# A change to a kernel

A Trainium2 kernel in raw Bass for eight cores. Each change is traced through the code before it is run; then its result is given, and at the end why.

## The inputs

From the reference program:

~~~python
D_MODEL = 1024
BATCH = 8
SEQ = 4096
DEPTH = 1
N_META = 16
SWA_HEADS = 8
SWA_KV_HEADS = 2
SWA_HEAD_DIM = 64
SWA_WIDTH = SWA_HEADS * SWA_HEAD_DIM
SWA_KV_WIDTH = SWA_KV_HEADS * SWA_HEAD_DIM
WINDOW = 128
GLA_HEADS = 4
GLA_WIDTH = D_MODEL - SWA_WIDTH
GLA_V_DIM = GLA_WIDTH // GLA_HEADS
GLA_K_DIM = GLA_V_DIM // 2
GLA_K_WIDTH = GLA_HEADS * GLA_K_DIM
GLA_GATE_RANK = 16
GLA_TAU = 16.0
GLA_CHUNK = 64
D_FF = ((8 * D_MODEL + 3 * 256 - 1) // (3 * 256)) * 256
LN_EPS = 1e-5
RMS_EPS = 1e-6
ALPHA = (2.0 * DEPTH) ** 0.25
BETA = (8.0 * DEPTH) ** -0.25
IN_SPLITS = (SWA_WIDTH, SWA_KV_WIDTH, SWA_KV_WIDTH,
             GLA_K_WIDTH, GLA_K_WIDTH, GLA_WIDTH,
             GLA_WIDTH, GLA_GATE_RANK)
D_IN = int(sum(IN_SPLITS))
NEG_INF = -1e30
def setup_inputs(seed: int = 0) -> dict:
    key = jax.random.key(seed)
    ks = jax.random.split(key, 20)
    f32 = jnp.float32
    nrm = lambda k, shape, s: jax.random.normal(k, shape, dtype=f32) * s
    col_scale = np.ones((D_IN,), dtype=np.float32)
    off = np.concatenate([[0], np.cumsum(IN_SPLITS)])
    col_scale[off[2]:off[3]] = BETA
    col_scale[off[5]:off[6]] = BETA
    return {
        "x": nrm(ks[0], (BATCH, SEQ, D_MODEL), 1.0),
        "meta_tokens": nrm(ks[1], (N_META, D_MODEL), 1.0),
        "ln_in_g": 1.0 + nrm(ks[2], (D_MODEL,), 0.02),
        "ln_in_b": nrm(ks[3], (D_MODEL,), 0.02),
        "w_in": nrm(ks[4], (DEPTH, D_MODEL, D_IN), D_MODEL ** -0.5) * jnp.asarray(col_scale),
        "b_in": nrm(ks[5], (DEPTH, D_IN), 0.02),
        "w_gate_lr2": nrm(ks[6], (DEPTH, GLA_GATE_RANK, GLA_K_WIDTH), GLA_GATE_RANK ** -0.5),
        "b_gate_lr2": nrm(ks[7], (DEPTH, GLA_K_WIDTH), 0.1),
        "attn_sinks": nrm(ks[8], (DEPTH, SWA_HEADS), 0.5),
        "gla_norm_g": 1.0 + nrm(ks[9], (DEPTH, GLA_V_DIM), 0.02),
        "w_out": nrm(ks[10], (DEPTH, D_MODEL, D_MODEL), BETA * D_MODEL ** -0.5),
        "ln1_g": 1.0 + nrm(ks[11], (DEPTH, D_MODEL), 0.02),
        "ln1_b": nrm(ks[12], (DEPTH, D_MODEL), 0.02),
        "w_ffn_gate": nrm(ks[13], (DEPTH, D_MODEL, D_FF), D_MODEL ** -0.5),
        "w_ffn_up": nrm(ks[14], (DEPTH, D_MODEL, D_FF), D_MODEL ** -0.5),
        "w_ffn_down": nrm(ks[15], (DEPTH, D_FF, D_MODEL), BETA * D_FF ** -0.5),
        "ln2_g": 1.0 + nrm(ks[16], (DEPTH, D_MODEL), 0.02),
        "ln2_b": nrm(ks[17], (DEPTH, D_MODEL), 0.02),
    }
~~~

## The kernel

This version passes the check below. Parts that the changes do not touch are left out, as marked.

~~~python
import numpy as np
from contextlib import ExitStack
import ml_dtypes
import concourse.bass as bass
import concourse.mybir as mybir
from concourse.bass_utils import run_bass_kernel_spmd
F32 = mybir.dt.float32
BF16 = mybir.dt.bfloat16
AF = mybir.ActivationFunctionType
ALU = mybir.AluOpType
D = 1024
NM = 16
DFF = 2816
NFC = DFF // 128
# ... lines 15 to 17 left out
TB = 512
LN8 = float(np.log(0.125))
NS = 5
NWI, NWD = 9, 11
C_TRI, C_Q, C_K, C_QG, C_KG, C_GLR, C_GN, C_SINK, C_NH, C_EPS = 0, 128, 136, 138, 140, 142, 143, 144, 152, 156
NC32 = 160
B_ID, B_CUR, B_PREV, B_ONE, B_ONEM = 0, 128, 256, 384, 448
NC16 = 512
V_GLA, V_SWA, V_R = 0, 512, 640
def host_consts():
    bf = ml_dtypes.bfloat16
    j = np.arange(128)[:, None]
    i = np.arange(128)[None, :]
    c = {}
    c16 = np.zeros((128, NC16), np.float32)
    c16[:, B_ID:B_ID + 128] = np.eye(128)
    c16[:, B_CUR:B_CUR + 128] = j <= i
    c16[:, B_PREV:B_PREV + 128] = j > i
    c16[:, B_ONE:B_ONE + 64] = 1.0
    c16[0:16, B_ONEM:B_ONEM + 64] = 1.0
    c16[32, B_ONEM:B_ONEM + 64] = 1.0
# ... lines 39 to 59 stand in the diff
    s = [(("k", b, 0), 1.8), (("vs", b, 0), 2.0), (("gl", b, 0), 1.8), (("q", b, 0), 1.8), (("q", b, 1), 1.8)]
    s += [(("lg", b, 0), 1.0), (("lg", b, 1), 1.0), (("sp", b, 0), 0.0), (("q", b, 2), 1.8), (("q", b, 3), 1.8)]
    s += [(("cu", b, 0), 1.0), (("cu", b, 1), 1.0)]
    s += [(("qg", b, 0), 1.8), (("qg", b, 1), 1.8), (("kg", b, 0), 1.8), (("kg", b, 1), 1.8)]
    s += [(("vg", b, 0), 3.6), (("vg", b, 1), 3.6), (("rg", b, 0), 3.6), (("rg", b, 1), 3.6)]
# ... lines 65 to 77 stand in the diff
    d = [[dn[n]] if dn else [] for n in range(22)]
    n0 = lambda kind, j: [(kind, b + 1, j)] if nxt else []
    s = [("c1", b, 0), ("c1", b, 1)] + d[0] + [("ot", b, 3)] + d[1] + d[2] + [("op", b, 3), ("n1", b, 3)]
    s += d[3] + [("t1", b, 0)] + d[4] + [("m1", b, 3), ("c1", b, 2)] + d[5] + [("t1", b, 1)] + n0("ln", 0) + d[6] + d[7]
    s += [("c1", b, 3), ("t1", b, 2)] + n0("m0", 0) + d[8] + d[9] + n0("c0", 0) + [("t1", b, 3)] + d[10] + n0("ln", 1)
    s += d[11] + n0("t0", 0) + d[12] + n0("m0", 1) + d[13] + n0("c0", 1) + n0("ln", 2) + d[14] + n0("t0", 1)
    s += d[15] + n0("m0", 2) + n0("ln", 3) + d[16] + n0("c0", 2) + d[17] + n0("m0", 3) + d[18] + n0("t0", 2)
    s += d[19] + n0("c0", 3) + d[20] + d[21] + n0("t0", 3)
    return s
def first_order(nblk):
    casts = [("cf", 0, i) for i in range(NFC + NWD)]
    e = lambda *kinds: [(k[:2], 0, int(k[2:])) for k in kinds]
# ... lines 90 to 106 stand in the diff
def spread(order, casts):
    out, n, need = [], 0, {("gu", i): ("cf", 0, i) for i in range(NFC)}
    need.update({("wd", i): ("cf", 0, NFC + i) for i in range(NWD)})
    for step in order:
        kind, b, i = step
        if kind in ("gg", "gp", "dn"):
            c = need[CHUNK[kind](i)]
            while c in casts:
# ... lines 115 to 121 stand in the diff
    order, casts = first_order(nblk)
    for b in range(nblk):
        if b == 1:
            order = spread(order, casts)
# ... lines 126 to 128 left out
        if b + 1 == nblk:
# ... lines 130 to 145 left out
        total, at, most = sum(w for _, w in front), 0.0, early
        for n, (step, w) in enumerate(front):
# ... lines 148 to 169 left out
    for step in order:
        kind, b, i = step
        if kind in CHUNK:
# ... lines 173 to 183 left out
    for step in order:
        kind, b, i = step
        k = NBANK.get(kind, 0)
        if kind in NBANK_META and b == 0 and (kind not in ("lg", "cu", "kg") or i == 1) and (kind != "rg" or i == 0):
# ... lines 188 to 195 left out
        self.engine, self.met = engine, {}
    def wait_ge(self, s, v):
        if v > self.met.get(s.name, 0):
            self.engine.wait_ge(s, v)
            self.met[s.name] = v
def build(nblk):
    S = nblk * TB
    nc = bass.Bass("TRN2", target_bir_lowering=False, dynamic_dma_scratch_size=4096)
    di = lambda n, s, d=F32: nc.dram_tensor(n, s, d, kind="ExternalInput").ap()
    x = di("x", [S, D])
    meta = di("meta_tokens", [NM, D])
    lnv = di("lnv", [6, D])
    w_in = di("w_in", [NWI, 128, 2048])
    w_glr = di("w_glr", [128, 128])
    c32 = di("c32", [128, NC32])
    btok = di("btok", [1152])
    wg2 = di("wg2", [32, 256])
    w_out = di("w_out", [2, 128, 4096])
# ... lines 214 to 222 stand in the diff
    wd_s = nc.dram_tensor("wd_s", [NWD, 128, 2048], BF16).ap()
    order = step_order(nblk)
    wnum, wchunks, wlast = weight_plan(order)
    banks = bank_plan(order)
    lnn = numbered(order, ("ml", "ln", "n1", "n2"))
    htn = numbered(order, ("c0", "c1"))
    for step, n in numbered(order, ("t0", "t1")).items():
# ... lines 230 to 232 left out
    with ExitStack() as es:
        sb = lambda n, s, d: es.enter_context(nc.sbuf_tensor(n, s, d))
        WS = [sb(f"WS{i}", [128, 2048], BF16) for i in range(NS)]
        W_OUT = sb("W_OUT", [128, 8, D], BF16)
        WGL = sb("WGL", [128, 8, 16], BF16)
        LNC = sb("LNC", [128, 6, D], F32)
        BTOK = sb("BTOK", [128, 1152], F32)
        C32 = sb("C32", [128, NC32], F32)
        C16 = sb("C16", [128, NC16], BF16)
        WG2 = sb("WG2", [32, 256], F32)
        TOK = [sb(f"TOK{i}", [128, D], F32) for i in range(12)]
        HB = [sb(f"HB{i}", [128, D], BF16) for i in range(2)]
# ... lines 245 to 260 stand in the diff
        G32 = sb("G32", [128, 4, TB], F32)
        EBL = sb("EBL", [128, 2, 2, 4], F32)
        QTZ = sb("QTZ", [128, 4, TB], BF16)
        KTT = sb("KTT", [128, 2, TB], BF16)
        VG = sb("VG", [128, 4, TB], BF16)
# ... lines 266 to 275 left out
        PB = [es.enter_context(nc.psum_tensor(f"PB{i}", [128, 512], F32)) for i in range(8)]
# ... lines 277 to 281 left out
        WOF = TOK[8:12]
# ... lines 283 to 289 left out
        IDB = C16[:, B_ID:B_ID + 128]
        TRI = C32[:, C_TRI:C_TRI + 128]
        MCUR = C16[:, B_CUR:B_CUR + 128]
# ... lines 293 to 300 stand in the diff
        m_cast = [sem(f"m_cast{i}") for i in range(6)]
        m_wc = [sem(f"m_wc{i}") for i in range(NWI)]
        m_wb = [sem(f"m_wb{i}") for i in range(NWI)]
        m_meta = sem("m_meta")
        (p_meta, p_ht, p_k, p_vs, p_gl, p_lg, p_cu, p_q, p_qg, p_kg, p_vg, p_rg, p_kt, p_a, p_o, p_u, p_ot, p_op,
         p_sc, p_pv, p_gu, p_dn, p_dt) = (sem(n) for n in (
            "p_meta", "p_ht", "p_k", "p_vs", "p_gl", "p_lg", "p_cu", "p_q", "p_qg", "p_kg", "p_vg", "p_rg", "p_kt", "p_a",
            "p_o", "p_u", "p_ot", "p_op", "p_sc", "p_pv", "p_gu", "p_dn", "p_dt"))
        (a_set, a_meta, a_hb, a_ht, a_kp, a_k, a_glr, a_ge, a_sp, a_cu, a_q, a_tg, a_kh, a_sq, a_ot, a_pt, a_ptm, a_sg) = (
# ... lines 310 to 319 stand in the diff
        @block.sync
        def _(sp):
            on = Waits(sp)
            def load_weights(n):
# ... lines 324 to 352 left out
                sp.dma_start(out=WS[n % NS][:], in_=src).then_inc(m_ws[n % NS], 16)
            loaded, kept = NS, 0
            for step in order:
                kind, b, i = step
                if kind == "set":
                    sp.dma_start(out=XM, in_=meta).then_inc(m_meta, 16)
                    sp.dma_start(out=C32[:], in_=c32).then_inc(m_c32, 16)
                    sp.dma_start(out=C16[:], in_=c16).then_inc(m_c16, 16)
                    sp.dma_start(out=LNC[:, 0, :], in_=lnv[0].partition_broadcast(128)).then_inc(m_ln0, 16)
                    sp.dma_start(out=LNC[:, 1, :], in_=lnv[1].partition_broadcast(128)).then_inc(m_ln0, 16)
# ... lines 363 to 374 stand in the diff
                        on.wait_ge(a_set, 7)
                    t = 4 * b + i
                    sp.dma_start(out=TOK[s][:], in_=x[t * 128:(t + 1) * 128, :]).then_inc(m_x[s], 16)
                elif kind in CHUNK and b == 0 and CHUNK[kind](i) == ("wi", kept):
                    c = kept
# ... lines 380 to 390 stand in the diff
            for s in range(12):
                on.wait_ge(m_out[s], 16 * ((nblk - 1 - s // 4) // 3 + 1))
        @block.gpsimd
        def _(pool):
# ... lines 395 to 399 left out
            def cast_in(c):
                pool.dma_start(out=WS[c][:] if c < NS else WX[c - NS], in_=w_in[c]).then_inc(m_wc[c], 16)
            for step in order:
# ... lines 403 to 413 stand in the diff
                    else:
                        cast(i, wd_s[i - NFC], w_fd[i - NFC])
                elif kind in ("ml", "ln", "n1", "n2"):
                    n = lnn[step]
                    L = LNS[n % 4][0:16] if kind == "ml" else LNS[n % 4]
                    on.wait_ge(m_c32, 16)
                    on.wait_ge(d_lv, n + 1)
                    pool.tensor_tensor(out=L[:, 14:15], in0=L[:, 14:15], in1=C32[0:L.shape[0], C_NH:C_NH + 1],
                                       op=ALU.pow).then_inc(g_rs, 1)
# ... lines 423 to 442 stand in the diff
                                       op=ALU.add).then_inc(g_se, 1)
                    on.wait_ge(g_se, T + 1)
                    pool.tensor_tensor(out=SS[:, T % 2, :], in0=SS[:, T % 2, :], in1=C32[:, C_NH:C_NH + 4],
                                       op=ALU.pow).then_inc(g_ss, 1)
        @block.tensor
        def _(pe):
# ... lines 449 to 455 left out
            def weights(step):
                kind, b, i = step
                if (b,) + CHUNK[kind](i) not in wnum:
                    c = CHUNK[kind](i)[1]
                    on.wait_ge(m_wc[c], 16)
                    return WX[c - NS]
                n = wslot(step)
                if n < NS:
                    on.wait_ge(m_wc[n], 16)
# ... lines 465 to 472 left out
            for step in order:
# ... lines 474 to 479 left out
                if kind == "lo":
                    on.wait_ge(m_c16, 16)
# ... lines 482 to 487 left out
                elif kind in ("t0", "t1"):
                    n = htn[("c" + kind[1], b, i)]
                    on.wait_ge(m_c16, 16)
# ... lines 491 to 606 left out
                elif kind == "o":
                    on.wait_ge(d_vg, 4 * b + 4)
                    on.wait_ge(d_am, T + 1)
                    on.wait_ge(d_sbf, T + 1)
# ... lines 611 to 624 left out
                elif kind == "ot":
                    on.wait_ge(d_ost, 2 * T + 2)
                    on.wait_ge(d_og, T + 1)
# ... lines 628 to 634 left out
                elif kind == "op":
                    on.wait_ge(m_wout, 16)
                    on.wait_ge(a_set, 7)
                    on.wait_ge(a_ot, T + 1)
                    for hf in range(2):
                        o = bank(bk[hf], d_h1, 2 * T + hf + 1)
                        mm_group(o[:, :], [(OT[i % 2][:, kk, :], W_OUT[:, kk, hf * 512:(hf + 1) * 512])
                                           for kk in range(8)]).then_inc(p_op, 1)
                elif kind == "sc":
                    n, j, k = 8 * b + i, i // 2, i % 2
                    t = 4 * b + j
                    qv = QST[:, 4 * k:4 * k + 4, j * 128:(j + 1) * 128]
                    n0 = 2 * n - min(n, 2)
                    on.wait_ge(m_aug, 48)
                    on.wait_ge(a_q, 8 * b + 8)
# ... lines 650 to 668 stand in the diff
                    on.wait_ge(d_set, NDSET)
# ... lines 670 to 678 stand in the diff
                    n = b * NFC + i
                    W = weights(step)
                    on.wait_ge(a_ht, htn[("c1", b, 3)] + 1)
                    o = bank(4 + 2 * (i % 2), d_sg, n + 1)
                    mm_group(o[:, :], [(W[:, kk * 128:(kk + 1) * 128], HT1[:, kk, :]) for kk in range(8)]).then_inc(p_gu, 1)
                elif kind == "gp":
                    n = b * NFC + i
                    W = weights(step)
                    o = bank(5 + 2 * (i % 2), d_at, n + 1)
                    mm_group(o[:, :], [(W[:, 1024 + kk * 128:1024 + (kk + 1) * 128], HT1[:, kk, :]) for kk in range(8)]).then_inc(p_gu, 1)
                elif kind == "dn":
# ... lines 690 to 694 left out
                    on.wait_ge(d_at, b * NFC + 2 * s + 2)
# ... lines 696 to 713 left out
        def _(act):
            on = Waits(act)
            for step in order:
# ... lines 717 to 719 left out
                if kind == "lo":
# ... lines 721 to 726 left out
                    on.wait_ge(m_c32, 16)
# ... lines 728 to 742 left out
                elif kind == "k":
# ... lines 744 to 752 left out
                    if b == 0:
                        on.wait_ge(p_meta, 2)
                        for k in range(2):
                            rows = slice(64 * k, 64 * k + 64)
                            act.activation(out=KMT[0:64, k, :, :], in_=PB[bk[1]][rows, 0:16].unsqueeze(1)
                                           .broadcast_to([64, 32, 16]), func=AF.Identity, bias=bias(C_K + k, rows),
                                           scale=1.0).then_inc(a_meta, 1)
                elif kind == "gl":
# ... lines 761 to 763 left out
                    act.activation(out=GLR[0:16, :], in_=PB[bk[0]][0:16, :], func=AF.Identity, bias=bias(C_GLR, slice(0, 16)),
                                   scale=1.0).then_inc(a_glr, 1)
                    if b == 0:
                        on.wait_ge(p_meta, 4)
                        act.activation(out=GLRM[0:16, :], in_=PB[bk[1]][0:16, 0:16], func=AF.Identity,
                                       bias=bias(C_GLR, slice(0, 16)), scale=1.0).then_inc(a_meta, 1)
                elif kind == "lg":
# ... lines 771 to 773 left out
                    act.activation(out=GE[:, 2 * i:2 * i + 2, :], in_=PB[bk[0]][:, :].rearrange("p (j c) -> p j c", j=2),
                                   func=AF.Exp, scale=-1.0).then_inc(a_ge, 1)
                    if b == 0 and i == 1:
                        on.wait_ge(p_meta, 5)
                        act.activation(out=GEM, in_=PB[bk[1]][0:16, 0:256], func=AF.Exp, scale=-1.0).then_inc(a_meta, 1)
# ... lines 779 to 784 left out
                elif kind == "cu":
                    on.wait_ge(p_cu, 2 * b + i + 1)
                    on.wait_ge(a_cu, 2 * b)
                    on.wait_ge(d_og, 4 * b)
                    if b > 0:
                        on.wait_ge(d_sbf, 4 * b + 1)
                    src = PB[bk[0]]
                    act.activation(out=EBL[:, b % 2, i, :], in_=src[:].rearrange("p (j c) -> p j c", j=4)[:, :, 127], func=AF.Exp)
                    act.activation(out=EB1[:, i, :], in_=src[:, :], func=AF.Exp, bias=LN8, scale=1.0)
                    act.activation(out=EB2[:, i, :], in_=src[:, :], func=AF.Exp, scale=-1.0).then_inc(a_cu, 1)
                    if b == 0 and i == 1:
                        on.wait_ge(p_meta, 6)
                        v = PB[bk[1]][:, 0:32].rearrange("p (k t) -> p k t", k=2)
                        act.activation(out=EB2M, in_=v, func=AF.Exp, scale=-1.0).then_inc(a_meta, 1)
                        act.activation(out=EBL[:, 1, :, 3], in_=v[:, :, 15], func=AF.Exp).then_inc(a_meta, 1)
                elif kind == "kg" and b == 0 and i == 1:
# ... lines 801 to 806 stand in the diff
                    for r in range(2):
                        rows = slice(64 * r, 64 * r + 64)
                        act.activation(out=QST[0:64, 2 * i + r, :], in_=PB[bk[0]][rows, :], func=AF.Identity,
                                       bias=bias(C_Q + 2 * i + r, rows), scale=0.125).then_inc(a_q, 1)
                elif kind == "rg":
                    for m in range(2):
                        n = 4 * b + 2 * i + m
                        on.wait_ge(d_r, n + 1)
# ... lines 815 to 820 stand in the diff
                elif kind == "o":
                    on.wait_ge(p_o, T + 1)
                    on.wait_ge(d_og, T - 1)
                    on.wait_ge(a_sq, T)
                    for h in range(4):
                        ins = act.activation(out=SQJ[:, h * 128:(h + 1) * 128], in_=PB[bk[0]][:, h * 128:(h + 1) * 128], func=AF.Square,
# ... lines 827 to 839 stand in the diff
                elif kind == "sc":
                    n, k = 8 * b + i, i % 2
# ... lines 842 to 860 stand in the diff
            def norm_first(n, t, L, gain):
                P = t.shape[0]
# ... lines 863 to 868 left out
                dve.tensor_scalar(out=L[:, 14:15], in0=L[:, 13:14], scalar1=LN_EPS, scalar2=None, op0=ALU.add).then_inc(d_lv, 1)
                dve.scalar_tensor_tensor(out=t, in0=t, scalar=L[:, 12:13], in1=LNC[0:P, gain, :], op0=ALU.subtract,
                                         op1=ALU.mult).then_inc(d_lt, 1)
            def norm_last(n, t, L, gain):
                P = t.shape[0]
                on.wait_ge(g_rs, n + 1)
                on.wait_ge(d_lt, n + 1)
                dve.scalar_tensor_tensor(out=t, in0=t, scalar=L[:, 14:15], in1=LNC[0:P, gain + 1, :], op0=ALU.mult,
                                         op1=ALU.add).then_inc(d_lo, 1)
            for step in order:
# ... lines 879 to 881 left out
                if kind == "set":
# ... lines 883 to 889 left out
                    dve.memset(VS[:, :, :, 64:65], 1.0).then_inc(d_set, 1)
                    dve.memset(QTZ[:], 0.0)
                elif kind == "ml":
                    on.wait_ge(m_meta, 16)
                    on.wait_ge(m_ln0, 32)
# ... lines 895 to 898 left out
                elif kind == "gl" and b == 0:
                    on.wait_ge(d_set, 4)
                    on.wait_ge(a_set, 2)
                    on.wait_ge(m_c16, 16)
                    for h in range(8):
                        k, g = h // 4, h % 4
                        ins = dve.tensor_scalar(out=PTM[32:33, k, g * 128:(g + 1) * 128].rearrange("p (a c) -> p a c", a=2), in0=C16[32:33, B_ONE:B_ONE + 64].unsqueeze(1)
                                                .broadcast_to([1, 2, 64]), scalar1=C32[32:33, C_SINK + h:C_SINK + h + 1],
                                                scalar2=None, op0=ALU.mult)
                    ins.then_inc(d_set, 1)
                elif kind in ("ln", "n1", "n2"):
                    s = tok(b, i)
                    if kind == "ln":
# ... lines 912 to 920 stand in the diff
                    n = lnn[({"m0": "ln", "m1": "n1", "m2": "n2"}[kind], b, i)]
                    norm_last(n, TOK[tok(b, i)][:], LNS[n % 4], {"m0": 0, "m1": 2, "m2": 4}[kind])
                elif kind == "vs":
                    on.wait_ge(p_vs, b + 1)
                    on.wait_ge(m_btok, 16)
                    if b > 0:
                        on.wait_ge(d_vs, b)
                        dve.tensor_copy(out=VS[:, 0, :, 0:64], in_=VS[:, 4, :, 0:64]).then_inc(d_vp, 1)
# ... lines 929 to 935 left out
                    if b == 0:
                        on.wait_ge(p_meta, 3)
                        on.wait_ge(d_set, 1)
                        dve.tensor_tensor(out=VM[0:16, :, 0:64], in0=PB[bk[1]][0:16, 0:128].rearrange("p (k d) -> p k d", k=2),
                                          in1=BTOK[0:16, V_SWA:V_SWA + 128].rearrange("p (k d) -> p k d", k=2),
                                          op=ALU.add).then_inc(d_meta, 1)
# ... lines 942 to 949 left out
                elif kind == "kg":
                    on.wait_ge(p_kg, 2 * b + i + 1)
                    on.wait_ge(a_cu, 2 * b + i + 1)
                    dve.scalar_tensor_tensor(out=KTT[:, i, :], in0=PB[bk[0]][:, :], scalar=bias(C_KG + i), in1=EB2[:, i, :],
                                             op0=ALU.add, op1=ALU.mult).then_inc(d_kg, 1)
# ... lines 955 to 961 left out
                elif kind == "vg":
                    for m in range(2):
                        on.wait_ge(p_vg, 4 * b + 2 * i + m + 1)
                        on.wait_ge(m_btok, 16)
# ... lines 966 to 973 left out
                elif kind == "rg":
                    on.wait_ge(d_qg, 2 * b + 2)
                    on.wait_ge(d_kg, 2 * b + 2)
                    on.wait_ge(d_og, 4 * b)
                    for m in range(2):
# ... lines 979 to 981 left out
                        dve.tensor_tensor(out=G32[:, 2 * m:2 * m + 2, i * 256:(i + 1) * 256],
                                          in0=PB[bk[m]][:, :].rearrange("p (j c) -> p j c", j=2),
                                          in1=BTOK[:, c:c + 256].unsqueeze(1).broadcast_to([128, 2, 256]), op=ALU.add).then_inc(d_r, 1)
                    if b == 0 and i == 0:
                        on.wait_ge(p_meta, 11)
                        on.wait_ge(a_meta, 9)
                        dve.tensor_copy(out=U[:], in_=PB[bk[2]][:, 0:256].rearrange("p (k c) -> p k c", k=2)).then_inc(d_meta, 1)
# ... lines 989 to 991 left out
                        ins.then_inc(d_sbf, 1)
                    for m in range(2):
# ... lines 994 to 996 left out
                        dve.scalar_tensor_tensor(out=v, in0=TH[m], scalar=1.0, in1=v, op0=ALU.add, op1=ALU.mult).then_inc(d_rg, 1)
                elif kind == "am":
                    on.wait_ge(p_a, T + 1)
                    on.wait_ge(m_c16, 16)
                    dve.tensor_tensor(out=AM[:], in0=PB[bk[0]][:].rearrange("p (h c) -> p h c", h=4),
                                      in1=MCUR.unsqueeze(1).broadcast_to([128, 4, 128]), op=ALU.mult).then_inc(d_am, 1)
                elif kind == "o":
                    on.wait_ge(p_u, T + 1)
                    on.wait_ge(a_cu, 2 * b + 2)
                    on.wait_ge(d_sbf, T + 1)
# ... lines 1007 to 1013 left out
                    for p in range(2):
                        ins = dve.tensor_scalar(out=SBF[:, p, :], in0=U[:, p, :], scalar1=EBL[:, b % 2, p, i:i + 1], scalar2=None,
                                                op0=ALU.mult)
                    ins.then_inc(d_sbf, 1)
                elif kind == "og":
                    on.wait_ge(g_ss, T + 1)
                    on.wait_ge(p_ot, T)
                    on.wait_ge(d_rg, 4 * b + 4)
                    obk = banks[("o", b, i)]
                    for h in range(4):
                        cs = slice(h * 128, (h + 1) * 128)
# ... lines 1025 to 1030 stand in the diff
                    on.wait_ge(p_pv, n + 1)
                    on.wait_ge(d_ost, n - 1)
                    v = pb[:, 0:260].rearrange("p (g c) -> p g c", g=4)
                    dve.reciprocal(out=RDEN[:, n % 2, :], in_=v[:, :, 64]).then_inc(d_rd, 1)
                    on.wait_ge(d_rd, n + 1)
                    on.wait_ge(p_ot, 4 * b + j - 3)
                    dve.tensor_tensor(out=OSB[:, j, k * 256:(k + 1) * 256].rearrange("p (g c) -> p g c", g=4), in0=v[:, :, 0:64],
                                      in1=RDEN[:, n % 2, :].unsqueeze(2).broadcast_to([128, 4, 64]), op=ALU.mult).then_inc(d_ost, 1)
                elif kind == "op":
                    for hf in range(2):
                        cs = slice(hf * 512, (hf + 1) * 512)
                        on.wait_ge(p_op, 2 * T + hf + 1)
                        t = TOK[tok(b, i)]
                        dve.scalar_tensor_tensor(out=t[:, cs], in0=t[:, cs], scalar=ALPHA, in1=PB[bk[hf]][:, :],
                                                 op0=ALU.mult, op1=ALU.add).then_inc(d_h1, 1)
# ... lines 1046 to 1052 stand in the diff
                    on.wait_ge(p_gu, 2 * n + 2)
# ... lines 1054 to 1060 stand in the diff
                    t = TOK[tok(b, i)]
                    dve.scalar_tensor_tensor(out=t[:, 512:1024], in0=t[:, 512:1024], scalar=ALPHA, in1=PB[i][:, :],
                                             op0=ALU.mult, op1=ALU.add).then_inc(d_hr, 1)
                elif kind == "dn" and i % 11 == 10 and not (b + 1 == nblk and i == 21):
# ... lines 1065 to 1067 left out
                    for j in range(4):
                        t = TOK[tok(b, j)]
                        on.wait_ge(d_lo, lnn[("n1", b, j)] + 1)
                        dve.scalar_tensor_tensor(out=t[:, cs], in0=t[:, cs], scalar=ALPHA, in1=PB[4 + j][:, :],
                                                 op0=ALU.mult, op1=ALU.add).then_inc(d_hr, 1)
# ... lines 1073 to 1109 left out
def kernel(**inputs):
    Bn, S, _ = np.asarray(inputs["x"]).shape
# ... lines 1112 to 1115 left out
~~~

## The check

Each version is built for the chip and then run in the instruction-level simulator with its race detector on. The run must end, and the outputs must be finite and agree with the reference within bounds. A version can fail by a data race, a semaphore race, a deadlock, NaN or inf, wrong values, a read of memory that it has not written, or a refusal by the build. The simulator fills memory that was never written with NaN and refuses most reads of bytes that still belong to an earlier tile. The race detector takes semaphore waits and drains, with what follows from them, as order. Queue order serves between TensorE's matmuls and transposes, except in the row-tile case below; on another engine it does not order a compute instruction's write after an earlier compute instruction's read, whatever the distance. It also counts as data races, when nothing orders them, two engines on one PSUM bank and 32-partition quadrant, reads included; two matmuls from different row tiles of one tiling mode into one bank and quadrant; and two Pool instructions in which different Q7 cores both read or both write the same 16 partitions, the cores being counted from each operand's start partition. A wait on an engine's compute instruction covers its earlier compute instructions. Most reads of SBUF or PSUM bytes last written under another tensor's name are refused, padding included.

## Change 1, to the kernel above

~~~diff
--- before.py
+++ after.py
@@ -39,21 +39,21 @@
     c["c16"] = c16.astype(bf)
     slopes = 2.0 ** (-8.0 * (np.arange(8) + 1) / 8.0)
     a = np.arange(128)
-    qrows = np.zeros((3, 8, TB), np.float32)
+    tile = np.arange(TB) // 128
+    qrows = np.zeros((4, 8, TB), np.float32)
     for h in range(8):
         qrows[0, h, :] = slopes[h]
         qrows[1, h, :] = -slopes[h] * np.tile(a, TB // 128)
-        qrows[2, h, :] = -128.0 * slopes[h]
+        qrows[2, h, :] = 128.0 * slopes[h]
+        qrows[3, h, :] = -128.0 * slopes[h] * (tile + 1)
     c["qrows"] = qrows.astype(bf)
-    kb = np.zeros((3, 2, 640), np.float32)
+    kb = np.ones((4, 2, 640), np.float32)
     kb[0, :, :] = np.tile(a, 5)[None, :]
-    kb[1] = 1.0
-    kb[2] = 1.0
+    kb[2, :, :] = (np.arange(640) // 128)[None, :]
     c["kbrows"] = kb.astype(bf)
-    km = np.zeros((3, 2, 32, 16), np.float32)
+    km = np.ones((4, 2, 32, 16), np.float32)
     km[0] = (np.arange(16) - 16.0)[None, None, :]
-    km[1] = 1.0
-    km[2] = np.arange(32)[None, :, None]
+    km[2] = (1.0 - 4.0 * (np.arange(32) // 4))[None, :, None]
     c["kmrows"] = km.astype(bf)
     return c
 def front_steps(b):
@@ -65,13 +65,13 @@
     return s
 def tile_steps(b, j):
     half = ("half", 0, 0)
-    s = [("sc", b, 2 * j), half, ("kt", b, j), ("am", b, j), half]
+    s = [("sc", b, 2 * j), half, ("mk", b, 2 * j), ("kt", b, j), ("am", b, j), half]
     s += [("ot", b, j - 1)] if j > 0 else []
     s += [half, ("pv", b, 2 * j), half]
     s += [("op", b, j - 1), ("n1", b, j - 1)] if j > 0 else []
-    s += [("sc", b, 2 * j + 1), half]
+    s += [("sc", b, 2 * j + 1), half, ("mk", b, 2 * j + 1), ("o", b, j), half]
     s += [("m1", b, j - 1)] if j > 0 else []
-    s += [("o", b, j), half, half, ("pv", b, 2 * j + 1), ("og", b, j), half]
+    s += [half, ("pv", b, 2 * j + 1), ("og", b, j), half]
     return s
 def end_steps(b, nblk, dn):
     nxt = b + 1 < nblk
@@ -90,17 +90,17 @@
     n0 = lambda kind, j: [(kind, 1, j)] if nblk > 1 else []
     order = [("set", 0, 0)] + e("ln0", "ln1", "m00", "c00", "ln2", "m01", "t00", "c01", "ln3", "m02", "t01", "c02", "ml0", "m03",
                                 "t02", "lo0", "c03", "t03")
-    steps = [step for step, _ in front_steps(0)][:12]
-    steps += [("xl", 1, j) for j in range(4)] if nblk > 1 else []
-    steps += e("sc0", "qg0", "qg1", "pv0", "sc1", "kg0", "kg1", "pv1", "sc2", "vg0", "pv2", "vg1", "sc3", "rg0", "pv3", "rg1")
-    steps += e("sc4", "kt0", "am0", "pv4") + n0("ln", 0) + [("sc", 0, 5), ("o", 0, 0)] + n0("m0", 0) + [("pv", 0, 5), ("og", 0, 0)]
-    steps += e("sc6", "kt1", "am1", "ot0", "pv6", "op0", "n10", "sc7") + [("o", 0, 1)] + e("m10", "pv7", "og1", "c10")
-    steps += e("kt2", "am2", "ot1", "op1", "n11", "t10") + [("o", 0, 2)] + e("m11", "og2", "c11")
-    steps += e("kt3", "am3", "ot2", "op2", "n12", "t11") + [("o", 0, 3)] + e("m12", "og3", "c12")
-    steps += e("ot3", "op3", "n13", "t12", "m13", "c13", "t13")
+    steps = [("xl", 1, j) for j in range(4)] if nblk > 1 else []
+    steps += [step for step, _ in front_steps(0)][:12]
+    steps += e("sc0", "qg0", "mk0", "sc1", "qg1", "mk1", "pv0", "sc2", "kg0", "mk2", "pv1", "sc3", "kg1", "mk3", "pv2", "sc4", "vg0")
+    steps += e("mk4", "pv3", "sc5", "vg1", "mk5", "pv4") + n0("ln", 0) + e("sc6", "rg0", "mk6", "pv5") + n0("m0", 0)
+    steps += e("sc7", "kt0", "am0", "rg1", "mk7", "pv6") + [("o", 0, 0)]
+    steps += e("kt1", "am1", "og0", "pv7", "ot0") + [("o", 0, 1)] + e("kt2", "am2", "og1", "op0", "n10", "ot1") + [("o", 0, 2)]
+    steps += e("kt3", "am3", "og2", "m10", "op1", "c10", "n11", "ot2") + [("o", 0, 3)] + e("og3", "m11", "op2", "t10", "c11", "n12")
+    steps += e("ot3", "m12", "op3", "t11", "c12", "n13", "t12", "m13", "c13", "t13")
     for n, step in enumerate(steps):
         order.append(step)
-        if n >= 8 and n % (3 if n < 24 else 4) == 0:
+        if n >= 20 and n % 5 == 0:
             order += casts[:1]
             casts = casts[1:]
     return order, casts
@@ -115,7 +115,7 @@
                 out.append(casts.pop(0))
         out.append(step)
         n += 1 if n or kind == "gg" else 0
-        if casts and n and n % 2 == 0:
+        if casts and n and n % 3 == 0:
             out.append(casts.pop(0))
     return out
 def step_order(nblk):
@@ -214,9 +214,9 @@
     w_gu = di("w_gu", [NFC, 128, 2048])
     w_fd = di("w_fd", [NWD, 128, 2048])
     c16 = di("c16", [128, NC16], BF16)
-    qrows = di("qrows", [3, 8, TB], BF16)
-    kbrows = di("kbrows", [3, 2, 640], BF16)
-    kmrows = di("kmrows", [3, 2, 32, 16], BF16)
+    qrows = di("qrows", [4, 8, TB], BF16)
+    kbrows = di("kbrows", [4, 2, 640], BF16)
+    kmrows = di("kmrows", [4, 2, 32, 16], BF16)
     out = nc.dram_tensor("out", [S, D], F32, kind="ExternalOutput").ap()
     wi_s = nc.dram_tensor("wi_s", [NWI, 128, 2048], BF16).ap()
     gu_s = nc.dram_tensor("gu_s", [NFC, 128, 2048], BF16).ap()
@@ -245,16 +245,16 @@
         HT0 = sb("HT0", [128, 8, TB], BF16)
         HMT = sb("HMT", [128, 8, 16], BF16)
         HT1 = sb("HT1", [128, 8, TB], BF16)
-        QST = sb("QST", [67, 8, TB], BF16)
-        KST = sb("KST", [67, 2, 640], BF16)
+        QST = sb("QST", [128, 8, TB], BF16)
+        KST = sb("KST", [128, 2, 640], BF16)
         VS = sb("VS", [128, 5, 2, 65], BF16)
-        KMT = sb("KMT", [67, 2, 32, 16], BF16)
+        KMT = sb("KMT", [128, 2, 32, 16], BF16)
         VM = sb("VM", [128, 2, 65], BF16)
-        PT = sb("PT", [128, 2, TB], BF16)
+        PT = [sb(f"PT{i}", [128, 2, TB], BF16) for i in range(2)]
         PTM = sb("PTM", [128, 2, TB], BF16)
         RDEN = sb("RDEN", [128, 2, 4], F32)
         AT = sb("AT", [128, NFC, TB], BF16)
-        SGF = sb("SGF", [128, TB], F32)
+        SGF = [sb(f"SGF{i}", [128, TB], F32) for i in range(2)]
         GLR = sb("GLR", [32, TB], F32)
         GLRM = sb("GLRM", [32, 16], F32)
         GE = sb("GE", [128, 4, 256], F32)
@@ -293,8 +293,8 @@
         MPREV = C16[:, B_PREV:B_PREV + 128]
         bias = lambda c, rows=slice(0, 128): C32[rows, c:c + 1]
         sem = lambda n: es.enter_context(nc.semaphore(n))
-        m_ln0, m_lnc, m_c16, m_c32, m_wg2, m_aug, m_btok, m_wgl, m_wout, m_wof = (
-            sem(n) for n in ("m_ln0", "m_lnc", "m_c16", "m_c32", "m_wg2", "m_aug", "m_btok", "m_wgl", "m_wout", "m_wof"))
+        m_ln0, m_lnc, m_c16, m_c32, m_wg2, m_aug, m_btok, m_wgl, m_wout, m_wof, m_ln2 = (
+            sem(n) for n in ("m_ln0", "m_lnc", "m_c16", "m_c32", "m_wg2", "m_aug", "m_btok", "m_wgl", "m_wout", "m_wof", "m_ln2"))
         m_x = [sem(f"m_x{i}") for i in range(12)]
         m_out = [sem(f"m_out{i}") for i in range(12)]
         m_ws = [sem(f"m_ws{i}") for i in range(NS)]
@@ -310,10 +310,10 @@
             sem(n) for n in ("a_set", "a_meta", "a_hb", "a_ht", "a_kp", "a_k", "a_glr", "a_ge", "a_sp", "a_cu", "a_q", "a_tg", "a_kh",
                              "a_sq", "a_ot", "a_pt", "a_ptm", "a_sg"))
         (d_set, d_meta, d_ls, d_lv, d_lt, d_lo, d_vp, d_vs, d_qg, d_kg, d_vg, d_r, d_rg, d_am, d_u, d_sbf, d_og, d_rd, d_ost,
-         d_h1, d_sg, d_at, d_hr) = (sem(n) for n in (
+         d_h1, d_sg, d_at, d_hr, d_pt) = (sem(n) for n in (
             "d_set", "d_meta", "d_ls", "d_lv", "d_lt", "d_lo", "d_vp", "d_vs", "d_qg", "d_kg", "d_vg", "d_r", "d_rg", "d_am", "d_u",
-            "d_sbf", "d_og", "d_rd", "d_ost", "d_h1", "d_sg", "d_at", "d_hr"))
-        g_set, g_rs, g_se, g_ss, g_pt = (sem(n) for n in ("g_set", "g_rs", "g_se", "g_ss", "g_pt"))
+            "d_sbf", "d_og", "d_rd", "d_ost", "d_h1", "d_sg", "d_at", "d_hr", "d_pt"))
+        g_set, g_rs, g_se, g_ss = (sem(n) for n in ("g_set", "g_rs", "g_se", "g_ss"))
         NDSET = 8
         ncast = lambda name, i: {"gu": 0, "wd": NFC}[name] + i
         block = es.enter_context(nc.Block())
@@ -363,12 +363,15 @@
                     for j in range(4):
                         sp.dma_start(out=TOK[j][:], in_=x[j * 128:(j + 1) * 128, :]).then_inc(m_x[j], 16)
                     sp.dma_start(out=WG2[:], in_=wg2).then_inc(m_wg2, 16)
-                    sp.dma_start(out=QST[64:67, :, :], in_=qrows).then_inc(m_aug, 16)
-                    sp.dma_start(out=KST[64:67, :, :], in_=kbrows).then_inc(m_aug, 16)
-                    sp.dma_start(out=KMT[64:67, :, :, :], in_=kmrows).then_inc(m_aug, 16)
                     sp.dma_start(out=BTOK[:], in_=btok.partition_broadcast(128)).then_inc(m_btok, 16)
+                    on.wait_ge(g_set, 3)
+                    sp.dma_start(out=QST[64:68, :, :], in_=qrows).then_inc(m_aug, 16)
+                    sp.dma_start(out=KST[64:68, :, :], in_=kbrows).then_inc(m_aug, 16)
+                    sp.dma_start(out=KMT[64:68, :, :, :], in_=kmrows).then_inc(m_aug, 16)
                 elif kind == "xl":
                     s = tok(b, i)
+                    if b == 1:
+                        on.wait_ge(m_wc[NWI - 1], 16)
                     if b >= 3:
                         on.wait_ge(m_out[s], 16 * (b // 3))
                     if b == 2:
@@ -380,11 +383,9 @@
                     on.wait_ge(m_wc[c], 16)
                     sp.dma_start(out=wi_s[c], in_=WS[c][:] if c < NS else WX[c - NS]).then_inc(m_wb[c], 16)
                     kept += 1
-                    if kept == 8:
-                        for k in range(4):
-                            sp.dma_start(out=WOF[k][:], in_=w_out[1, :, k * 1024:(k + 1) * 1024]).then_inc(m_wof, 16)
-                        for k in range(2, 6):
-                            sp.dma_start(out=LNC[:, k, :], in_=lnv[k].partition_broadcast(128)).then_inc(m_lnc, 16)
+                    if kept == NWI:
+                        for k in range(4, 6):
+                            sp.dma_start(out=LNC[:, k, :], in_=lnv[k].partition_broadcast(128)).then_inc(m_ln2, 16)
                 elif kind in CHUNK and (b,) + CHUNK[kind](i) in wnum and wslot(step) == loaded:
                     load_weights(loaded)
                     loaded += 1
@@ -403,11 +404,13 @@
                 kind, b, i = step
                 T = 4 * b + i
                 if kind == "set":
+                    pool.memset(QST[64:128, :, :], 0.0).then_inc(g_set, 1)
+                    pool.memset(KST[64:128, :, :], 0.0).then_inc(g_set, 1)
+                    pool.memset(KMT[64:128, :, :, :], 0.0).then_inc(g_set, 1)
+                    on.wait_ge(g_set, 3)
                     on.wait_ge(m_x[1], 16)
                     cast_in(0)
                     pool.dma_start(out=WGL[:].rearrange("p k n -> p (k n)"), in_=w_glr).then_inc(m_wgl, 16)
-                elif kind == "qg" and b == 0 and i == 0:
-                    pool.dma_start(out=W_OUT[:, 0:4, :].rearrange("p k n -> p (k n)"), in_=w_out[0]).then_inc(m_wout, 16)
                 elif kind == "cf":
                     if i < NFC:
                         cast(i, gu_s[i], w_gu[i])
@@ -423,20 +426,12 @@
                     if kind == "ln" and b == 0:
                         cast_in(2 * i + 1)
                         cast_in(2 * i + 2)
+                        if i == 3:
+                            pool.dma_start(out=W_OUT[:, 0:4, :].rearrange("p k n -> p (k n)"), in_=w_out[0]).then_inc(m_wout, 16)
                 elif kind == "m2":
                     s = tok(b, i)
                     on.wait_ge(d_lo, lnn[("n2", b, i)] + 1)
                     pool.dma_start(out=out[T * 128:(T + 1) * 128, :], in_=TOK[s][:]).then_inc(m_out[s], 16)
-                elif kind == "sc":
-                    n = 8 * b + i
-                    n0 = 2 * n - min(n, 2)
-                    nt = 1 if n < 2 else 2
-                    for t, m in ((0, MCUR), (1, MPREV))[:nt]:
-                        on.wait_ge(m_c16, 16)
-                        on.wait_ge(a_pt, n0 + t + 1)
-                        v = PT[:, t, :].rearrange("p (g q) -> p g q", g=4)
-                        pool.tensor_tensor(out=v, in0=v, in1=m.unsqueeze(1).broadcast_to([128, 4, 128]),
-                                           op=ALU.mult).then_inc(g_pt, 1)
                 elif kind == "og":
                     on.wait_ge(a_sq, T + 1)
                     pool.tensor_tensor(out=SS[:, T % 2, :], in0=SS[:, T % 2, :], in1=C32[:, C_EPS:C_EPS + 4],
@@ -650,19 +645,19 @@
                     on.wait_ge(a_k, 2 * b + 2)
                     on.wait_ge(a_meta, 4)
                     o = bank(bk[0], a_pt, n0 + 1)
-                    pe.matmul(o[:, :], lhsT=KST[0:66, k, 128 + 128 * j:256 + 128 * j], rhs=qv[0:66], start=True,
+                    pe.matmul(o[:, :], lhsT=KST[:, k, 128 + 128 * j:256 + 128 * j], rhs=qv, start=True,
                               stop=True).then_inc(p_sc, 1)
                     if t > 0:
                         o = bank(bk[1], a_pt, n0 + 2)
-                        pe.matmul(o[:, :], lhsT=KST[0:67, k, 128 * j:128 + 128 * j], rhs=qv[0:67], start=True,
+                        pe.matmul(o[:, :], lhsT=KST[:, k, 128 * j:128 + 128 * j], rhs=qv, start=True,
                                   stop=True).then_inc(p_sc, 1)
                     o = bank(bk[2], a_ptm, n + 1)
-                    pe.matmul(o[0:16, :], lhsT=KMT[0:67, k, t, :], rhs=qv[0:67], start=True, stop=True).then_inc(p_sc, 1)
+                    pe.matmul(o[0:16, :], lhsT=KMT[:, k, t, :], rhs=qv, start=True, stop=True).then_inc(p_sc, 1)
                 elif kind == "pv":
                     n, j, k = 8 * b + i, i // 2, i % 2
                     t = 4 * b + j
                     n0 = 2 * n - min(n, 2)
-                    on.wait_ge(g_pt, n0 + (2 if t > 0 else 1))
+                    on.wait_ge(d_pt, n + 1)
                     on.wait_ge(a_ptm, n + 1)
                     on.wait_ge(d_vs, b + 1)
                     on.wait_ge(d_meta, 1)
@@ -670,9 +665,9 @@
                     pb = bank(bk[0], d_ost, n + 1)
                     for g in range(4):
                         o, gc = pb[:, g * 65:(g + 1) * 65], slice(g * 128, (g + 1) * 128)
-                        pe.matmul(o, lhsT=PT[:, 0, gc], rhs=VS[:, j + 1, k, :], start=True, stop=False)
+                        pe.matmul(o, lhsT=PT[k][:, 0, gc], rhs=VS[:, j + 1, k, :], start=True, stop=False)
                         if t > 0:
-                            pe.matmul(o, lhsT=PT[:, 1, gc], rhs=VS[:, j, k, :], start=False, stop=False)
+                            pe.matmul(o, lhsT=PT[k][:, 1, gc], rhs=VS[:, j, k, :], start=False, stop=False)
                         ins = pe.matmul(o, lhsT=PTM[:, k, gc], rhs=VM[:, k, :], start=False, stop=True)
                     ins.then_inc(p_pv, 1)
                 elif kind == "gg":
@@ -801,6 +796,11 @@
                     on.wait_ge(p_meta, 8)
                     act.activation(out=KHM, in_=PH[bk[2]][0:16, 0:256], func=AF.Copy).then_inc(a_meta, 1)
                 elif kind == "q":
+                    if b == 0 and i == 2:
+                        for m in range(4):
+                            act.dma_start(out=WOF[m][:], in_=w_out[1, :, m * 1024:(m + 1) * 1024]).then_inc(m_wof, 16)
+                        for m in range(2, 4):
+                            act.dma_start(out=LNC[:, m, :], in_=lnv[m].partition_broadcast(128)).then_inc(m_lnc, 16)
                     on.wait_ge(p_q, 4 * b + i + 1)
                     on.wait_ge(a_set, 1)
                     on.wait_ge(a_q, 8 * b)
@@ -815,6 +815,13 @@
                         on.wait_ge(d_rg, n - 1)
                         act.activation(out=TH[m], in_=G32[:, 2 * m:2 * m + 2, i * 256:(i + 1) * 256], func=AF.Tanh,
                                        scale=0.5).then_inc(a_tg, 1)
+                    if T == 1:
+                        on.wait_ge(m_wof, 64)
+                        act.mul(out=C32[:, C_GN:C_GN + 1], in_=C32[:, C_GN:C_GN + 1], mul=0.5).then_inc(a_set, 1)
+                        on.wait_ge(a_set, 3)
+                        for k in range(4):
+                            act.activation(out=W_OUT[:, 4 + k, :], in_=WOF[k][:], func=AF.Identity,
+                                           scale=C32[:, C_GN:C_GN + 1]).then_inc(a_set, 1)
                 elif kind == "kt":
                     on.wait_ge(p_kt, T + 1)
                     act.activation(out=KH[:], in_=PH[bk[0]][:, 0:256].rearrange("p (k t) -> p k t", k=2), func=AF.Copy).then_inc(a_kh, 1)
@@ -827,13 +834,6 @@
                                              scale=float(128.0 ** -0.5), accum_out=SS[:, T % 2, h:h + 1])
                     ins.then_inc(a_sq, 1)
                 elif kind == "ot":
-                    if T == 0:
-                        on.wait_ge(m_wof, 64)
-                        act.mul(out=C32[:, C_GN:C_GN + 1], in_=C32[:, C_GN:C_GN + 1], mul=0.5).then_inc(a_set, 1)
-                        on.wait_ge(a_set, 3)
-                        for k in range(4):
-                            act.activation(out=W_OUT[:, 4 + k, :], in_=WOF[k][:], func=AF.Identity,
-                                           scale=C32[:, C_GN:C_GN + 1]).then_inc(a_set, 1)
                     on.wait_ge(p_ot, T + 1)
                     on.wait_ge(p_op, 2 * T - 2)
                     act.activation(out=OT[i % 2][:], in_=PH[bk[0]].rearrange("p (k t) -> p k t", k=8), func=AF.Copy).then_inc(a_ot, 1)
@@ -842,19 +842,19 @@
                     t = 4 * b + i // 2
                     ns = 3 * n - min(n, 2)
                     on.wait_ge(p_sc, ns + 1)
-                    on.wait_ge(p_pv, n)
-                    act.activation(out=PT[:, 0, :], in_=PB[bk[0]][:, :], func=AF.Exp).then_inc(a_pt, 1)
+                    on.wait_ge(p_pv, n - 1)
+                    act.activation(out=PT[k][:, 0, :], in_=PB[bk[0]][:, :], func=AF.Exp).then_inc(a_pt, 1)
                     if t > 0:
                         on.wait_ge(p_sc, ns + 2)
-                        act.activation(out=PT[:, 1, :], in_=PB[bk[1]][:, :], func=AF.Exp).then_inc(a_pt, 1)
+                        act.activation(out=PT[k][:, 1, :], in_=PB[bk[1]][:, :], func=AF.Exp).then_inc(a_pt, 1)
                     on.wait_ge(p_sc, ns + (3 if t > 0 else 2))
                     on.wait_ge(d_set, NDSET)
                     act.activation(out=PTM[0:16, k, :], in_=PB[bk[2]][0:16, :], func=AF.Exp).then_inc(a_ptm, 1)
                 elif kind == "gg":
                     n = b * NFC + i
                     on.wait_ge(p_gu, 2 * n + 1)
-                    on.wait_ge(d_at, n)
-                    act.activation(out=SGF[:], in_=PB[4 if i % 2 == 0 else 6][:, :], func=AF.Tanh, scale=0.5).then_inc(a_sg, 1)
+                    on.wait_ge(d_at, n - 1)
+                    act.activation(out=SGF[i % 2][:], in_=PB[4 if i % 2 == 0 else 6][:, :], func=AF.Tanh, scale=0.5).then_inc(a_sg, 1)
         @block.vector
         def _(dve):
             on = Waits(dve)
@@ -912,9 +912,10 @@
                         on.wait_ge(m_ln0, 32)
                         on.wait_ge(m_x[s], 16 * (b // 3 + 1))
                     else:
-                        on.wait_ge(m_lnc, 64)
+                        on.wait_ge(m_lnc, 32)
                         on.wait_ge(d_h1, 2 * T + 2)
                         if kind == "n2":
+                            on.wait_ge(m_ln2, 32)
                             on.wait_ge(d_hr, 8 * b + 5 + i)
                     norm_first(lnn[step], TOK[s][:], LNS[lnn[step] % 4], {"ln": 0, "n1": 2, "n2": 4}[kind])
                 elif kind in ("m0", "m1", "m2"):
@@ -1025,6 +1026,14 @@
                         ins = dve.scalar_tensor_tensor(out=OGB[:, cs], in0=PB[obk[0]][:, cs], scalar=SS[:, T % 2, h:h + 1],
                                                        in1=G32[:, i, cs], op0=ALU.mult, op1=ALU.mult)
                     ins.then_inc(d_og, 1)
+                elif kind == "mk":
+                    n = 8 * b + i
+                    nt = 1 if n < 2 else 2
+                    on.wait_ge(m_c16, 16)
+                    on.wait_ge(a_pt, 2 * n - min(n, 2) + nt)
+                    v = PT[n % 2][:, 0:nt, :].rearrange("p t (g q) -> p t g q", g=4)
+                    dve.tensor_tensor(out=v, in0=v, in1=C16[:, B_CUR:B_CUR + 128 * nt].rearrange("p (t q) -> p t q", t=nt).unsqueeze(2)
+                                      .broadcast_to([128, nt, 4, 128]), op=ALU.mult).then_inc(d_pt, 1)
                 elif kind == "pv":
                     n, j, k = 8 * b + i, i // 2, i % 2
                     pb = PB[bk[0]]
@@ -1046,7 +1055,7 @@
                 elif kind == "gg":
                     n = b * NFC + i
                     on.wait_ge(a_sg, n + 1)
-                    dve.scalar_tensor_tensor(out=SGF[:], in0=SGF[:], scalar=1.0, in1=PB[4 + 2 * (i % 2)][:, :], op0=ALU.add,
+                    dve.scalar_tensor_tensor(out=SGF[i % 2][:], in0=SGF[i % 2][:], scalar=1.0, in1=PB[4 + 2 * (i % 2)][:, :], op0=ALU.add,
                                              op1=ALU.mult).then_inc(d_sg, 1)
                 elif kind == "gp":
                     n = b * NFC + i
@@ -1054,7 +1063,7 @@
                     on.wait_ge(d_sg, n + 1)
                     for c in range(NS, NWI):
                         on.wait_ge(m_wb[c], 16)
-                    dve.scalar_tensor_tensor(out=AT[:, i, :], in0=SGF[:], scalar=0.5, in1=PB[5 + 2 * (i % 2)][:, :], op0=ALU.mult,
+                    dve.scalar_tensor_tensor(out=AT[:, i, :], in0=SGF[i % 2][:], scalar=0.5, in1=PB[5 + 2 * (i % 2)][:, :], op0=ALU.mult,
                                              op1=ALU.mult).then_inc(d_at, 1)
                 elif kind == "dt":
                     on.wait_ge(p_dt, i + 1)
~~~

### Trace

1. Hunks, in order.
- Host rows: `qrows`, `kbrows`, `kmrows` go from 3 to 4 rows with a new position encoding.
- `tile_steps`, `first_order`, `spread`: new step `mk`, block 0 reordered, casts sparser.
- SBUF: QST, KST and KMT become 128 partitions; PT and SGF become two tensors each.
- Semaphores: `m_ln2` and `d_pt` added, `g_pt` removed.
- SP: augmentation DMAs wait on `g_set`; `xl` for b=1 waits on `m_wc[NWI-1]`; LNC 4..5 load at `kept == NWI`; WOF and LNC 2..3 leave this queue.
- Pool: three memsets, W_OUT load moved to `ln` i=3, mask multiply removed.
- PE: `sc` contracts 128 rows; `pv` waits on `d_pt`.
- ACT: WOF and LNC DMAs at `q` i=2, W_OUT scaling moved to `rg` T=1, PT and SGF waits loosened by one.
- DVE: `mk` multiplies the masks; `n1`/`n2` waits change.

2. Encoding. The query rows are slope, -slope·a, 128·slope, -128·slope·(tile+1). The key rows are a, 1, slot, 1. The current tile j is in slot j+1, so 128·slope·((j+1)-(j+1)) = 0. The previous tile, slot j, gives -128·slope. Meta uses 1-4·(t//4): at t=6 (b=1, j=2) that is -3, and -3-3 = -6 tiles, as the old `np.arange(32)` row gave. At t=31, -27-4 = -31. All values are small integers times powers of two, hence exact in bf16. `np.ones` supplies rows 1 and 3. The copy of KST slot 4 into slot 0 is in left-out lines; if it took the augmentation rows the slot number would be wrong, but the printed ACT writes to QST and KMT go to rows 0:64 only.

3. Does the 128-row contraction read unwritten rows? Pool zeroes `QST[64:128]`, `KST[64:128]` and `KMT[64:128]`, g_set 1..3. SP runs `on.wait_ge(g_set, 3)` before writing 64:68, and PE waits `m_aug` 48 (three DMAs of 16). So rows 64..127 are ordered before `sc`. Rows 0:64 come from ACT under a_q, a_k and a_meta. KST slot 0 is skipped when t = 0. This closes.

4. Pool cores: the memsets start at partition 64, so cores 0..3 write partitions 64..127, which cores 4..7 write in later full-height instructions. Among the three memsets the cores agree. Before anything else Pool runs `on.wait_ge(g_set, 3)`. The Trainium skill's GPSIMD page says consecutive Pool instructions are no barrier between cores, and the check counts different Q7 cores writing the same 16 partitions as a data race when nothing orders them, so such a wait is called for and sits in the right place.

5. Start-up cycle? Pool then waits `m_x[1]`; SP issues the x loads before its g_set wait, and the memsets wait on nothing. `xl` b=1 holds SP until chunk 8, cast by Pool after `ln` i=3, which needs only the x and ln0 loads already issued. No cycle.

6. PT hand-off. Use n = 8b+i; k = i%2 = n%2. ACT waits `p_pv` n-1, meaning pv(n-2), the last reader of PT[k] and PTM slot k, is complete. For sc2 that is pv0, which stands before sc2 in the new list; sc3 needs pv1, sc6 needs pv4, sc7 needs pv5; each stands earlier. `mk` waits a_pt 2n-min(n,2)+nt: n=0 gives 1, n=1 gives 2, n=2 gives 4, n=7 gives 14, and the real increments total 1+1+6·2 = 14. PE waits `d_pt` n+1. In steady blocks the order is sc, mk, pv for each n. Both directions close.

7. Is `mk` legal? With nt=2, out and in0 are [128,2,4,128] and in1 is C16[128:384] as [128,2,(0)4,128]. B_PREV = B_CUR+128, so the masks adjoin and match slots 0 and 1. There are three free dims plus the partitions; the Trainium skill's page on DVE scalar operands names three 3-D patterns for this layout, with partitions carried separately per the SBUF page. Both inputs start in quadrant 0, in SBUF, bf16. No PSUM bank is taken, so `NBANK.get(kind, 0)` gives 0.

8. SGF: ACT waits `d_at` n-1, so gp(n-2), the last user of SGF[i%2], is done. NFC = 22 is even, so parity holds across blocks: block 1, i=0 is n=22, waits d_at 21, i.e. n=20, which used SGF0. Closed. DVE `gp` still waits d_sg n+1.

9. Weights. At `q` i=2 ACT issues four WOF DMAs (m_wof 64) and two LNC DMAs (m_lnc 32). `rg` T=1 waits 64, multiplies C_GN (a_set 3), waits 3, scales four slices (a_set 7). `op` waits a_set 7 and m_wout 16. The block-2 `xl` into TOK[8:12] waits a_set 7. Could the early WOF load hit a live alias of TOK[8:12]? The old load on SP waited on weight DMAs and no compute, so no compute alias could have been safe there either. LNC 4..5: `kept` reaches 9 at rg1, m_ln2 32, waited for by `n2`. Gains 2..3 are under `m_lnc` 32. All counts match.

10. Block 0 reorder, single buffers. AM: DVE am1 waits p_a 2, and PE issues o0 before am1; the Trainium skill's TensorE page says matmuls complete in program order, so o0's reads are finished. KH follows the same way through p_kt. OGB: og1 waits p_ot 1, with ot0 before it; og3 needs ot2, also before. OT: ot2 needs p_op 2 (op0), ot3 needs p_op 4 (op1); both stand earlier. o(T) needs d_sbf T+1: rg0 gives 1, o0 gives 2.

11. Do kt0 and am0 before rg1 disturb EB or G32? They use KTT and QTZ, while rg's G32 write still waits d_qg and d_kg. og0 waits d_rg 4, and rg1 stands before o0. a_meta and p_meta order is kept: kg0, kg1, vg0, vg1, rg0 in sequence. `kept` order likewise.

12. o0 holds its bank until og0, with kt1 and am1 between. `bank_plan` is left out, but the plan is computed from the new order. In tile_steps the `half` points between o and og number two before and two after the change. Release always stands at an earlier step, except that o waits for og; nothing printed shows a reuse inside that gap.

13. Sparser casts: `spread` forces each cast ahead of its consumer by `while c in casts`. SP prefetch may wait for a later cast, but Pool gets there using chunks loaded earlier. No printed cycle.

14. Space: PT and SGF add 2 KiB each. QST, KST and KMT keep their bytes per partition. The printed tensors sum to 210744 of 229376-4096 = 225280 bytes; lines 266 to 275 hold the rest, so the total cannot be formed. About 14 KiB remains for them, which leaves real but unproven doubt.

15. Weighing: no printed race, count error or cycle survives. The riskiest new access is ACT overwriting PT[k] under the looser wait; `on.wait_ge(p_pv, n - 1)` with `d_pt` on PE closes it. Second is the zeroed row tail, closed by the two g_set waits. The residual risks are space and the left-out key copy. A pass is forecast.

Verdict before the run: it passes the check (chance of passing: 84 in 100).

### Result

The version passed the check. It also gave the right result on a Trainium2 chip.

## Why change 1 passed

A near version failed with a data race:

~~~text
RaceCondition: Serialization hazard (Pool instruction with Q7 core 0 writing SBUF partitions 64-79 then Pool instruction with Q7 core 4 writing SBUF partitions 64-79): the earlier instruction is Pool instruction #7 and engine Pool is only synchronized with Pool instructions through #4 when the current instruction issues; two Q7 cores both reading, or both writing, the same 16 SBUF partitions at the same time can corrupt data and hang the Pool engine (seen on trn2 hardware). Make the Pool engine wait for the earlier instruction's completion before it issues the current one.
Earlier instruction:
[cut]
~~~

From that version to this one:

~~~diff
--- before.py
+++ after.py
@@ -408,4 +408,5 @@
                     pool.memset(KST[64:128, :, :], 0.0).then_inc(g_set, 1)
                     pool.memset(KMT[64:128, :, :, :], 0.0).then_inc(g_set, 1)
+                    on.wait_ge(g_set, 3)
                     on.wait_ge(m_x[1], 16)
                     cast_in(0)
~~~

The change adds three Pool memsets that start at partition 64: `pool.memset(QST[64:128, :, :], 0.0)` and the same for KST and KMT. With cores counted from the operand's start partition, core 0 writes partitions 64-79 there. In a full-height Pool instruction the same partitions belong to core 4. Consecutive Pool instructions do not hold the cores together, as the Trainium skill's GPSIMD page states, so only a completed wait or an explicit drain on Pool separates the two mappings.

`on.wait_ge(g_set, 3)`, placed after the memsets on Pool's own stream, is that wait. The memsets raise `g_set` once each, so 3 means that all have completed.

The near version lacks exactly that line and nothing else. Its message names an earlier Pool instruction in which core 0 wrote partitions 64-79 and a later one in which core 4 writes them, with Pool synchronized only through #4. The earlier one is one of the memsets: of the Pool instructions printed they alone start at partition 64, and the added line waits for exactly them. The later one is not named; it is likely the first full-height Pool instruction, such as the `ALU.pow` of `ln`. SP's own `on.wait_ge(g_set, 3)` does not hold Pool.

The rule comes from the message; the skill page supports the need for the wait. The PT hand-off is closed separately by `on.wait_ge(p_pv, n - 1)` and `d_pt`.

The trace in hindsight. The forecast was right, and step 4 decided it: it found the core mapping of memsets starting at 64 and the wait that the near version lacks.

Step 5 is incomplete in "needs only the x and ln0 loads": Pool's `ln` also waits `m_c32`. SP issues that load before its g_set wait as well, so there is still no cycle. Step 9 is loose in "and no compute": Pool issues the cast of chunk 7, which the old load waited for, only after the `ln` i=3 power.

Step 15's ranking, "The riskiest new access is ACT overwriting PT[k]", is a judgement that no run shown tests. The near version's run shows a fault at the memsets, which that step placed second and described as "the zeroed row tail".

The recounts hold: a_pt 1+1+6·2 = 14, m_aug 48, a_set 7, m_lnc 32, m_ln2 32.

Steps 2, 7, 9, 11, 12, 13 and 14 leaned on left-out lines or inference: the key copy, the bank count of `mk`, the old aliasing argument, the operands of `kt` and `am`, the bank plan, the casts and the space. The pass settles these for the build and the simulator, and the chip result was right.

To carry over. When a change adds Pool instructions that start at a partition other than 0, count the Q7 cores from that start and look for a wait on Pool itself, on their completion, before the next Pool instruction that maps those partitions to other cores.
